# A change to a kernel

A Trainium2 kernel in raw Bass. Each change is traced through the code before it is run; then its result is given, and at the end why.

## The inputs

From the reference program:

~~~python
D_MODEL = 1024
BATCH = 1
SEQ = 128
DEPTH = 2
DEC_BATCH = 1
DEC_SEQ = 512
PAST_LEN = 128
GRID_W = 64
MIX_WIDTH = D_MODEL
CONV_CH = D_MODEL // 4
HYENA_CH = D_MODEL // 4
FOURIER_CH = D_MODEL // 4
HEAD_DIM = 64
N_Q_HEADS = (D_MODEL // 4) // HEAD_DIM
N_KV_HEADS = N_Q_HEADS // 2
Q_PER_KV = N_Q_HEADS // N_KV_HEADS
ATT_CH = N_Q_HEADS * HEAD_DIM
IN_COLS = 2 * CONV_CH + 3 * HYENA_CH + FOURIER_CH + (N_Q_HEADS + 2 * N_KV_HEADS) * HEAD_DIM
CONV_WIDTH = 31
SHORT_WIDTH = 3
HYENA_ORDER = 2
HYENA_EMB = 33
HYENA_FFN = 64
HYENA_DECAY_TARGET = 1e-2
HYENA_FAST_PCT = 0.3
HYENA_SLOW_PCT = 1.5
HYENA_SHIFT = 0.05
WINDOW = 128
ATT_BLOCK = 128
ROPE_BASE = 10000.0
N_GROUPS = 4
EXPERTS_PER_GROUP = 8
N_EXPERTS = N_GROUPS * EXPERTS_PER_GROUP
TOP_K = 2
D_EXPERT = 256
MOE_BLOCK = 256
N_MOD = 6
EPS = 1e-6
NEG_INF = -1e30
kernel_name = "hybrid_prefix_diffusion_trunk_step"
~~~

The reference program's inputs, by name, type and shape:

~~~text
x_prompt: float32 [1, 128, 1024]
x_sample: float32 [1, 512, 1024]
cache_k: float32 [1, 2, 128, 2, 64]
cache_v: float32 [1, 2, 128, 2, 64]
c: float32 [1, 1024]
c_ctx: float32 [1024]
ada_w: float32 [2, 1024, 6144]
ada_b: float32 [2, 6144]
norm1_g: float32 [2, 1024]
norm2_g: float32 [2, 1024]
w_in: float32 [2, 1024, 2048]
conv_dw_w: float32 [2, 31, 256]
conv_dw_b: float32 [2, 256]
conv_ln_g: float32 [2, 256]
conv_ln_b: float32 [2, 256]
hy_short_w: float32 [2, 3, 768]
hy_short_b: float32 [2, 768]
hy_fw1: float32 [2, 33, 64]
hy_fb1: float32 [2, 64]
hy_freq1: float32 [2, 64]
hy_fw2: float32 [2, 64, 64]
hy_fb2: float32 [2, 64]
hy_freq2: float32 [2, 64]
hy_fw3: float32 [2, 64, 1024]
hy_fb3: float32 [2, 1024]
hy_d: float32 [2, 2, 256]
attn_sink: float32 [2, 4]
w_out: float32 [2, 1024, 1024]
router_coarse_w: float32 [2, 1024, 4]
router_coarse_b: float32 [2, 4]
router_fine_w: float32 [2, 1024, 32]
router_fine_b: float32 [2, 32]
exp_gate: float32 [2, 32, 1024, 256]
exp_up: float32 [2, 32, 1024, 256]
exp_down: float32 [2, 32, 256, 1024]
norm_f_g: float32 [1024]
~~~

## The kernel

This version passes the check below. Parts that the changes do not touch are left out, as marked.

~~~python
import numpy as np
import concourse.bass as bass
from concourse import mybir
from contextlib import ExitStack
F32 = mybir.dt.float32
I32 = mybir.dt.int32
U32 = mybir.dt.uint32
ALU = mybir.AluOpType
ACT = mybir.ActivationFunctionType
AX = mybir.AxisListType
P = 128
D = 1024
KC = D // P
# ... lines 14 to 16 left out
DEPTH = 2
# ... lines 18 to 24 left out
NG, EPG, NE, FE = 4, 8, 32, 256
# ... lines 26 to 31 left out
HALF = D // 2
# ... lines 33 to 35 left out
NSTAT = NE - 2 * SLOTS
# ... lines 37 to 89 left out
def trunk(nc, io, out):
    ctx = ExitStack()
    with ctx:
# ... lines 93 to 119 left out
        ident, ones, mean_c, tri, mask_l, mask_r = [sq[:, i, :] for i in range(6)]
# ... lines 121 to 125 left out
        grow = sb("grow", [P, DEPTH, HALF])
# ... lines 127 to 192 left out
        fabs = [at(work, 3712, 2, 2, CH), at(work, 4096, 2, 2, CH)]
# ... lines 194 to 199 stand in the diff
        rtmp = at(work, 3072, 2, HALF)
# ... lines 201 to 212 left out
        gu_units = [[(0, 1), (3, 4), (6, 7)], [(0, 1), (3, 4), (6, 7), (9, 10)]]
# ... lines 214 to 239 left out
        before = kept(NT + 1, NE)
# ... lines 241 to 267 left out
        ps = ctx.enter_context(nc.psum_tensor("ps", [P, 8, 512], F32))
        G_dram = nc.dram_tensor("g_scratch", (DEPTH, 2, 2, 2, HALF), F32, kind="Internal").ap()
# ... lines 270 to 284 left out
        a_used = sem("a_used")
        row_ev = sem("row_ev")
        ada_t = sem("ada_t")
        mods_ok = sem("mods_ok")
# ... lines 289 to 356 left out
        hy_inv = sem("hy_inv")
        hy_zn = sem("hy_zn")
        gate_out = sem("gate_out")
# ... lines 360 to 413 left out
        per_layer = {s.num: n for s, n in (
            (a_used, 24), (row_ev, 3), (ada_t, 3), (mods_ok, 8), (par_ev, 3),
# ... lines 416 to 425 left out
            (hy_y, 6), (hy_inv, 4), (hy_zn, 4),
            (gate_out, 64), (gate_in, 32), (wo_mm, 10), (x_mid, 20), (hs_mm, 10), (hs_ev, 10),
            (hs_st[0], 48), (hs_st[1], 32), (ro_mm, 5), (ro_lg, 2), (ro_sub, 2), (ro_exp, 2), (ro_oh, 1), (ro_rank, 1), (ro_tab, 1),
            (ro_1h, 2), (ro_tm, 1), (ro_tok, 1), (ro_w, 1),
            (xg_in[0], 8 * NSTAT), (xg_in[1], 8 * NSTAT), (y_out[0], 8 * NSTAT - 16), (y_out[1], 8 * NSTAT - 16),
            (xt_mm, NSTAT), (xe_ok, NSTAT), (g_mm, NSTAT), (sg_ok, NSTAT), (hm_ok, NSTAT), (ht_mm, NSTAT),
            (he_ok, NSTAT), (y_mm, NSTAT), (ye_ok, NSTAT),
            *((s, 16) for s in yc_in), (yc_first, 5), (yc_sum, 10), (x_new, 5))}
        def nth(l, s, n):
            return per_layer[s.num] * l + n
        CONV_U, FOUR_U, ATT_U, HY_U, OUT_U = 0, 2, 3, 5, 8
# ... lines 437 to 443 stand in the diff
            return n % len(gu_units[l])
# ... lines 445 to 450 left out
        def gu_count(l, n):
            q = gu_slot(l, n)
            return w_count(l, OUT_U + q) + 32 * uses(l, gu_units, q, n + 1)
        def dn_count(l, n):
# ... lines 455 to 466 stand in the diff
            return before_[-1] + 1 if before_ else 0
# ... lines 468 to 489 left out
        def _(sp):
# ... lines 491 to 493 left out
            def ada_piece(p):
                l, b, k = p // 24, p % 24 // 8, p % 8
                if a_free(p):
                    sp.wait_ge(a_used, a_free(p))
                sp.dma_start(abuf(p, UNIT), io["ada_w"][l].rearrange("(p k) n -> p k n", k=KC)[:, k, UNIT * b:UNIT * (b + 1)]) \
                    .then_inc(a_sem(p), 16)
            def in_unit(l, j):
# ... lines 501 to 504 left out
                elif j == 6:
                    sp.wait_ge(fo_x, nth(l, fo_x, 5))
                elif j == 7:
# ... lines 508 to 513 stand in the diff
                if j == 0:
                    sp.wait_ge(at_mm, nth(l, at_mm, 5))
                else:
                    sp.wait_ge(hy_u, nth(l, hy_u, 2 * j + 1))
                if j == 3:
                    w = io["w_out"][l][3 * CH:4 * CH, :].rearrange("(g r d) n -> g d r n", g=2, r=2)
                    for g in range(2):
                        sp.dma_start(wbuf(OUT_U + j, 2, D)[g * HD:(g + 1) * HD], w[g]).then_inc(w_full[j % 4], 16)
                    return
                w = io["w_out"][l].rearrange("(i p) n -> p i n", p=P)
                sp.dma_start(wbuf(OUT_U + j, 2, D), w[:, 2 * j:2 * j + 2, :]).then_inc(w_full[j % 4], 16)
# ... lines 525 to 527 left out
            def half_turns(l):
                sp.wait_ge(at_ev, nth(l, at_ev, 6))
# ... lines 530 to 541 stand in the diff
            table(sq, "sq", const_in)
            sp.dma_start(X[:, 0:4, :], io["x_sample"][0].rearrange("(t p) d -> p t d", p=P)).then_inc(x_in, 16)
# ... lines 544 to 546 left out
            for p in range(8):
                ada_piece(p)
            for l in range(DEPTH):
# ... lines 550 to 552 left out
                    for dst, name in ((mix_p, "mix_p"), (mix_c, "mix_c"), (mix_s, "mix_s")):
                        table(dst, name, tab_in)
# ... lines 555 to 560 stand in the diff
                    for dst, name in ((rope, "rope"), (inv_p, "inv_p"), (iota, "iota")):
                        table(dst, name, tab_in)
                    for p in range(8, 18):
                        ada_piece(p)
# ... lines 565 to 568 left out
                if l == 0:
                    for p in range(18, 23):
                        ada_piece(p)
# ... lines 572 to 602 stand in the diff
                    sp.dma_start(units[u_], up[e]).then_inc(done, 16)
                def down_in(n, e, done):
                    sp.dma_start(units[dn_units[l][dn_slot(l, n)]], down[e]).then_inc(done, 16)
                def gate_up_next(n):
                    gate_up_in(n, l * NE + n, gu_sem(l, n) if n < NSTAT else d_wg[n % SLOTS])
                def down_next(n):
                    down_in(n, l * NE + n, dn_sem(l, n) if n < NSTAT else d_wd[n % SLOTS])
                gate = io["exp_gate"].rearrange("l e (p k) f -> (l e) p (k f)", k=KC)
                up = io["exp_up"].rearrange("l e (p k) f -> (l e) p (k f)", k=KC)
                down = io["exp_down"].rearrange("l e (p k) f -> (l e) p (k f)", k=2)
                ahead_g, ahead_d = len(gu_units[l]), len(dn_units[l])
# ... lines 614 to 624 stand in the diff
                if l:
                    sp.wait_ge(hs_mm, nth(l, hs_mm, 10))
                    gate_up_next(3)
                for n in range(NSTAT + SLOTS - ahead_d):
                    if n + ahead_d == NSTAT and l > 0:
                        sp.wait_ge(over_clear, l)
                    if n + ahead_g < NSTAT + SLOTS:
# ... lines 632 to 636 left out
                turns = sp.value_load(nturn[0:1, 0:1], min_val=SLOTS, max_val=(NBLK - NSTAT) // SLOTS)
                with sp.Fori(1, turns) as j:
                    for s in range(SLOTS):
                        e = sp.value_load(ebi[0:1, bass.ds(j * SLOTS + (s + NSTAT), 1)], min_val=0, max_val=NE - 1)
                        sp.wait_ge(d_g, j * SLOTS + (s - 1))
                        gate_up_in(NSTAT + s, l * NE + e, d_wg[s])
                        sp.wait_ge(d_y, j * SLOTS + (s - 1))
                        down_in(NSTAT + s, l * NE + e, d_wd[s])
# ... lines 645 to 650 left out
                    sp.wait_ge(d_yout[s], turns * 16 + 16)
# ... lines 652 to 660 stand in the diff
                    sp.sem_inc(over_clear)
# ... lines 662 to 668 left out
        def _(pool):
# ... lines 670 to 705 left out
            pool.memset(grow[:, :, :], 0.0).then_inc(set_up, 1)
            pool.memset(epsc[:, :], EPS).then_inc(set_up, 1)
            pool.wait_ge(set_up, 2)
            for l in range(DEPTH):
                for r0, name in ((0, "ada_b"), (6 * KC, "norm1_g"), (7 * KC, "norm2_g")):
                    src = io[name][l].rearrange("(r p) -> r p", p=P)
                    pool.dma_start(nbrow[l][r0:r0 + src.shape[0], :], src).then_inc(cond_in, 16)
# ... lines 713 to 721 left out
            pool.wait_ge(mods_ok, 3)
# ... lines 723 to 729 left out
            for l in range(DEPTH):
# ... lines 731 to 743 left out
                if l + 1 < DEPTH:
                    pool.wait_ge(kv_out, 32 * (l + 1))
                    pool.wait_ge(hy_zn, nth(l, hy_zn, 4))
# ... lines 747 to 762 left out
                for n in range(NSTAT):
# ... lines 764 to 766 left out
                    if n + SLOTS == NSTAT and l > 0:
                        pool.wait_ge(over_clear, l)
                    gather_rows(s, tabs[:, 0, n + SLOTS:n + SLOTS + 1], xg_in[s] if n + SLOTS < NSTAT else d_xg[s])
                    pool.wait_ge(ye_ok, nth(l, ye_ok, n + 1))
                    scatter_rows(s, tabs[:, 1, n:n + 1], y_out[s] if n + SLOTS < NSTAT else d_yout[s])
# ... lines 772 to 776 left out
                turns = pool.value_load(nturn[0:1, 0:1], min_val=SLOTS, max_val=(NBLK - NSTAT) // SLOTS)
                with pool.Fori(0, turns) as j:
                    for s in range(SLOTS):
# ... lines 780 to 783 left out
                        pool.tensor_copy(icol[:, s, 0:1], tabs[:, 0, bass.ds(j * SLOTS + (SLOTS + s + NSTAT), 1)])
                        pool.tensor_copy(icol[:, s, 1:2], tabs[:, 1, bass.ds(j * SLOTS + (s + NSTAT), 1)]).then_inc(d_ic, 1)
# ... lines 786 to 804 left out
        def _(pe):
            mm = nc.tensor.matmul
            tr = nc.tensor.transpose
            def ada(p):
                l, b, k = p // 24, p % 24 // 8, p % 8
                if k == 0 and p:
                    pe.wait_ge(row_ev, 3 * l + b)
                    pe.wait_ge(mods_ok, nth(l, mods_ok, (0, 3, 5)[b]))
                pe.wait_ge(a_sem(p), a_count(p))
                w = abuf(p, UNIT)
                for g in range(4):
                    last = mm(ps[32 * g:32 * g + 32, 5, :], c_act[:, k, :], w[:, 512 * g:512 * g + 512],
                              start=(k == 0), stop=(k == KC - 1))
                last.then_inc(a_used, 1)
            def ada_columns(l, b):
                pe.wait_ge(row_ev, 3 * l + b + 1)
                if b:
# ... lines 822 to 831 stand in the diff
                pe.wait_ge(fpar_in, 128 * (l + 1))
                tr(ps[0:FFN, b + 1, LP:LP + 4], frow[:, :], ident[0:4, 0:4])
# ... lines 834 to 875 left out
            def small_parameters(l):
# ... lines 877 to 879 left out
                for c in range(2):
                    tr(ps[:, b, c * ROWS:(c + 1) * ROWS], prm[:, c * P:(c + 1) * P], ident[0:ROWS, 0:ROWS])
                mm(ps[:, b, 104:144], ones[0:1, :], brow[:, :], start=True, stop=True)
                tr(ps[:, b, 144:272], ckv[:, 0, :], ident).then_inc(hy_lay, 1)
            def columns_of_x(l, n, t, banks):
                e = norm_event(l, n, t)
                pe.wait_ge(xn_ok, e + 1)
                rows = ycomb[t][:, 1, :] if l and n == 0 else xn[t % 2]
                for q in range(2):
                    for i in range(4):
                        k, dst = 4 * q + i, ps[:, banks[q], i * P:(i + 1) * P]
                        last = tr(dst, rows[:, k * P:(k + 1) * P], ident)
                    last.then_inc(n_mm, 1)
# ... lines 893 to 895 left out
            ada(0)
            filter_second(0)
            pe.wait_ge(cond_in, 224)
            for l in range(DEPTH):
                last = tr(ps[:, 4, 64 * l:64 * l + 64], nbrow[l], ident[0:64, 0:64])
            last.then_inc(ada_t, 1)
            for t in range(2):
                columns_of_x(0, 0, t, ((0, 1), (2, 3))[t % 2])
            ada(1)
# ... lines 905 to 907 left out
            for t in range(2, NT):
                pe.wait_ge(h_act, t - 1)
                pe.wait_ge(h_dve, t - 1)
                columns_of_x(0, 0, t, ((0, 1), (2, 3))[t % 2])
                filter_rows(0, 0, t)
                ada(t)
            filter_spectrum(0, 0, 0)
            ada(5)
            filter_spectrum(0, 0, 1)
            ada(6)
            filter_rest(0, 0)
            ada(7)
            ada_columns(0, 0)
            for l in range(DEPTH):
# ... lines 922 to 924 left out
                else:
                    pe.wait_ge(mods_ok, 3)
                pe.wait_ge(w_full[0], w_count(l, CONV_U))
                pe.wait_ge(w_full[1], w_count(l, CONV_U + 1))
                wc = [wbuf(CONV_U + h, 4, 512) for h in range(2)]
                for c in range(2):
                    for m in (2 + c, c):
                        for k in range(KC):
# ... lines 933 to 940 left out
                            place = 4 * (2 * c + (m < 2)) + k // 2
                            if l == 0 and k % 2 and 0 <= place - 1 < NT:
                                filter_rows(0, 1, place - 1)
                            elif l == 0 and k % 2 and place in (8, 10):
                                filter_spectrum(0, 1, place // 2 - 4)
                            elif l == 0 and k % 2 and place == 12:
# ... lines 947 to 952 stand in the diff
                w = wbuf(FOUR_U, KC, CH)
                pe.wait_ge(cv_glu, nth(l, cv_glu, 2))
                for t in range(NT):
# ... lines 956 to 966 stand in the diff
                for c in range(2):
                    for e in range(2):
# ... lines 969 to 972 left out
                        if l == 0:
                            ada(20 + 2 * c + e)
                for c in range(2):
                    mm(ps[:, 1 + c, 0:CH], fX[:, 4, c:CH:2], mix_p[:, 0, :], start=True, stop=True).then_inc(fo_a, 1)
                pe.wait_ge(w_full[3], w_count(l, ATT_U))
                pe.wait_ge(w_full[0], w_count(l, ATT_U + 1))
                wa = [wbuf(ATT_U + h, 4, 512) for h in range(2)]
                pe.wait_ge(fo_ae, nth(l, fo_ae, 6))
                for m, bank, col in ((0, 0, 0), (1, 1, 0), (2, 4, P)):
# ... lines 982 to 988 left out
                    if l == 0 and m == 0:
                        ada_columns(0, 2)
# ... lines 991 to 996 left out
                    last = mm(ps[:, 7, 0:256], hT[:, k, LS:T], wa[k // 4][:, k % 4, 256:512], start=(k == 0), stop=(k == KC - 1))
# ... lines 998 to 1004 stand in the diff
                        mm(ps[:, 3 + c, :], lhs, fA[:, c, q, 0:LS], start=(q == 0), stop=(q == 1))
# ... lines 1006 to 1013 left out
                for j in range(3):
                    pe.wait_ge(w_full[(HY_U + j) % 4], w_count(l, HY_U + j))
# ... lines 1016 to 1059 left out
                for i in range(NT):
                    lo, hi = max(i - 1, 0), min(i + 2, 4)
                    nk = 1 + hi - lo if i < 4 else 1
                    for h in range(4):
# ... lines 1064 to 1066 left out
                        for t in range(nk):
                            last = tr(ps[:, 4 + h % 2, t * P:(t + 1) * P], prob[:, h, t * P:(t + 1) * P], ident)
# ... lines 1069 to 1075 left out
                    for t in range(nk):
                        for kv in range(2):
                            if i == 4:
                                v = vtok[:, 4, kv * HD:(kv + 1) * HD]
                            elif t == 0:
# ... lines 1081 to 1089 left out
                for o in range(2):
                    for c in range(2):
                        if o:
                            pe.wait_ge(hy_zn, nth(l, hy_zn, c + 1))
                        for t in range(NT):
# ... lines 1095 to 1102 stand in the diff
                                  start=True, stop=True)
                    last.then_inc(hy_fz, 1)
                    for f in range(2):
                        for e in range(2):
                            for q in range(2):
                                for t in range(2):
                                    last = mm(ps[:, 2 * f + e, q * CH:(q + 1) * CH],
# ... lines 1110 to 1117 stand in the diff
                                if e == 0 and f == 0:
# ... lines 1119 to 1122 left out
                        for q in range(2):
# ... lines 1124 to 1131 stand in the diff
                    pe.wait_ge(w_full[j], w_count(l, OUT_U + j))
                wo = [wbuf(OUT_U + j, 2, D) for j in range(4)]
# ... lines 1134 to 1143 left out
                def rows_of_h(t):
                    for q in range(2):
                        for i in range(4):
                            last = tr(ps[:, 2 + q, i * P:(i + 1) * P], hT[:, 4 * q + i, t * P:(t + 1) * P], ident)
                        last.then_inc(hs_mm, 1)
                pe.wait_ge(par_in, 224 * (l + 1))
                if l == 0:
                    ada_columns(1, 0)
                for t in range(NT):
                    for h in range(2):
# ... lines 1154 to 1156 left out
                        for k in range(KC):
                            last = mm(ps[:, (4, 6, 7, 0)[n % 4], :], yT[:, k, t * P:(t + 1) * P],
# ... lines 1159 to 1174 stand in the diff
                            elif l == 0:
                                pe.wait_ge(mods_ok, nth(1, mods_ok, 3))
                            columns_of_x(l, 1, t - 1, (2, 3))
# ... lines 1178 to 1180 left out
                columns_of_x(l, 1, NT - 1, (7, 0))
# ... lines 1182 to 1196 left out
                def rows_in(s):
                    for k in range(4):
                        last = tr(ps[:, 0, k * P:(k + 1) * P], xg[:, s, k * P:(k + 1) * P], ident)
                    return last
                def gate_up(s, n):
                    w = [units[i].rearrange("p (k f) -> p k f", k=KC) for i in gu_units[l][gu_slot(l, n)]]
# ... lines 1203 to 1208 left out
                def hidden_in(s):
                    for k in range(2):
                        last = tr(ps[:, 2, k * BR:(k + 1) * BR], hid[BR:P, s, k:FE:2], ident[BR:P, BR:P])
# ... lines 1212 to 1221 left out
                for n in range(NSTAT):
# ... lines 1223 to 1226 left out
                    if l + 1 < DEPTH:
# ... lines 1228 to 1233 left out
                        elif n in (12, 13):
                            filter_spectrum(l + 1, 0, n - 12)
                        elif n == 14:
                            filter_rest(l + 1, 0)
                        elif 15 <= n < 15 + NT:
                            filter_rows(l + 1, 1, n - 15)
                        elif n in (20, 21):
                            filter_spectrum(l + 1, 1, n - 20)
                        elif n == 22:
                            filter_rest(l + 1, 1)
                        elif n == 24:
                            small_parameters(l + 1)
                    if n + 1 < NSTAT:
# ... lines 1247 to 1255 left out
                pe.wait_ge(ye_ok, nth(l, ye_ok, NSTAT))
                if l > 0:
                    pe.wait_ge(over_clear, l)
                turns = pe.value_load(nturn[0:1, 0:1], min_val=SLOTS, max_val=(NBLK - NSTAT) // SLOTS)
                pe.wait_ge(d_xg[0], 16)
                rows_in(0).then_inc(d_xt, 1)
                with pe.Fori(0, turns) as j:
                    for s in range(SLOTS):
# ... lines 1264 to 1266 left out
                        gate_up(s, NSTAT + s).then_inc(d_g, 1)
# ... lines 1268 to 1278 left out
                        down(s, NSTAT + s).then_inc(d_y, 1)
                pe.wait_ge(d_ye, turns * SLOTS + 1)
                if l + 1 < DEPTH:
# ... lines 1282 to 1284 left out
                    for t in range(NT):
                        e = norm_event(l + 1, 0, t)
# ... lines 1287 to 1293 stand in the diff
            def scaled_rows(l, n, t):
                act.wait_ge(st_dg, norm_event(l, n, t) + 1)
                rows = ycomb[t][:, 1, :] if l and n == 0 else xn[t % 2]
                A(rows, X[:, t, :], ACT.Copy, scale=stat[:, 2, n, t:t + 1]).then_inc(xn_ok, 1)
# ... lines 1298 to 1302 left out
            def modulate(l, n, t, bank):
                e = norm_event(l, n, t)
                g = 0 if t < 4 else 1
                act.wait_ge(n_mm, 2 * e + 1)
                for i in range(4):
                    last = A(hT[:, i, t * P:(t + 1) * P], ps[:, bank, i * P:(i + 1) * P], ACT.Identity,
                             scale=gain[:, l, n, i, g:g + 1], bias=mods[:, l, 2 * n, i, g:g + 1])
                last.then_inc(h_act, 1)
# ... lines 1311 to 1317 stand in the diff
            def filter_abs(l, o, t):
# ... lines 1319 to 1323 left out
            def filter_even(l, o, f):
# ... lines 1325 to 1328 left out
                A(ek[l][:, f, :, :], ps[:, FB, :].rearrange("p (q c) -> p q c", q=2), ACT.Copy).then_inc(hy_es, 1)
            def filter_store(l, o):
# ... lines 1331 to 1334 left out
                A(knew[:, :, 4, :], ps[:, FB, :].rearrange("p (q c) -> p q c", q=2), ACT.Copy).then_inc(hy_ke, 1)
# ... lines 1336 to 1346 left out
            def raw_rows(t):
                act.wait_ge(n_mm, 2 * t + 1)
                A(hT[:, 0:4, t * P:(t + 1) * P], ps[:, (0, 2)[t % 2], :].rearrange("p (k t) -> p k t", k=4), ACT.Copy).then_inc(h_act, 1)
# ... lines 1350 to 1371 left out
            ada_rows(0, 0)
            act.wait_ge(mods_ok, 3)
# ... lines 1374 to 1378 left out
            for l in range(DEPTH):
                for c in range(2):
# ... lines 1381 to 1383 left out
                    elif l == 0:
# ... lines 1385 to 1388 left out
                    act.wait_ge(cv_mm, nth(l, cv_mm, 2 * c + 1))
# ... lines 1390 to 1395 stand in the diff
                    ada_rows(0, 1)
                for t in range(NT):
                    act.wait_ge(fo_x, nth(l, fo_x, t + 1))
                    A(fX[:, t, :], ps[:, t, 0:CH], ACT.Copy).then_inc(fo_xe, 1)
                act.wait_ge(k_out, 32 * (l + 1))
                for c in range(2):
                    for e in range(2):
                        act.wait_ge(fo_a, nth(l, fo_a, 2 * c + e + 1))
                        A(feo[:, c, e, :, :], ps[:, (6, 7, 0, 3)[2 * c + e], :].rearrange("p (q t) -> p q t", q=2), ACT.Copy) \
                            .then_inc(fo_ae, 1)
                for c in range(2):
                    act.wait_ge(fo_a, nth(l, fo_a, 5 + c))
                    A(fA[:, c, :, LS:T], ps[:, 1 + c, 0:CH].rearrange("p (q t) -> p q t", q=2), ACT.Copy) \
                        .then_inc(fo_ae, 1)
                if l == 0:
                    ada_rows(0, 2)
                    act.wait_ge(ada_t, 3)
                for m in range(2):
                    act.wait_ge(at_mm, nth(l, at_mm, m + 1))
                    for (a, b), bank in ((GRP[0], m), (GRP[1], 2 + m)):
                        for h in range(2):
                            last = A(qraw[m * HD:(m + 1) * HD, h, a:b], ps[h * HD:(h + 1) * HD, bank, 0:b - a], ACT.Copy)
                        last.then_inc(at_ev, 1)
                act.wait_ge(at_mm, nth(l, at_mm, 3))
                A(kraw[:, 0:LS], ps[:, 4, :], ACT.Copy).then_inc(at_ev, 1)
                A(kraw[:, LS:T], ps[:, 2, P:2 * P], ACT.Copy).then_inc(at_ev, 1)
                act.wait_ge(at_mm, nth(l, at_mm, 4))
                A(vtok[:, 0:4, :], ps[:, 6, :].rearrange("p (t c) -> p t c", t=4), ACT.Copy).then_inc(at_ev, 1)
                act.wait_ge(at_mm, nth(l, at_mm, 5))
                A(vtok[:, 4, :], ps[:, 7, P:2 * P], ACT.Copy)
                A(kvo[:, :, :], ps[:, 7, 0:256].rearrange("p (q c) -> p q c", q=2), ACT.Copy).then_inc(at_ev, 1)
                for c in range(2):
                    act.wait_ge(fo_b, nth(l, fo_b, c + 1))
                    A(fm[:, c, 0:LS], ps[:, 3 + c, :], ACT.Copy)
                    A(fm[:, c, LS:T], ps[:, 5 + c, 0:LP], ACT.Copy).then_inc(fo_be, 1)
# ... lines 1431 to 1463 left out
                for i in range(NT):
                    nk = (3, 4, 4, 3, 1)[i]
                    for h in range(4):
# ... lines 1467 to 1469 left out
                        A(probT[:, h, 0:nk * P], ps[:, 4 + h % 2, 0:nk * P], ACT.Copy).then_inc(at_te, 1)
# ... lines 1471 to 1474 left out
                    A(yT[:, 6:8, i * P:(i + 1) * P], ps[:, 6, 0:2 * P].rearrange("p (q t) -> p q t", q=2), ACT.Copy) \
                        .then_inc(yd_ok, 1)
                for o in range(2):
                    for c in range(2):
                        act.wait_ge(hy_zt, nth(l, hy_zt, 2 * o + c + 1))
                        A(zs[:, 0:4, c * P:(c + 1) * P], ps[:, c, :].rearrange("p (t c) -> p t c", t=4), ACT.Copy)
                        A(zs[:, 4, c * P:(c + 1) * P], ps[:, 2 + c, 0:P], ACT.Copy).then_inc(hy_z, 1)
# ... lines 1482 to 1490 stand in the diff
                        if q == 0 and (l or t >= 2):
                            act.wait_ge(hs_st[t % 2], nth(l, hs_st[t % 2], 16 * (t // 2)))
                        A(htok[:, t % 2, :].rearrange("p (b k a) -> p k a b", b=KC, k=KC)[:, 4 * q:4 * q + 4, :, :],
                          ps[:, 2 + q, :].rearrange("p (k a b) -> p k a b", k=4, b=KC), ACT.Copy).then_inc(hs_ev, 1)
                    act.wait_ge(hs_ev, nth(l, hs_ev, 2 * t + 2))
                    act.dma_start(H_dram[t * P:(t + 1) * P, :], htok[:, t % 2, :]).then_inc(hs_st[t % 2], 16)
                for t in range(NT):
# ... lines 1498 to 1500 left out
                    statistics(l, 1, t, xn[t % 2])
# ... lines 1502 to 1512 stand in the diff
                act.wait_ge(ro_sub, nth(l, ro_sub, 2))
                A(emx[:, :], ediff[:, :], ACT.Exp).then_inc(ro_exp, 1)
                if l + 1 < DEPTH:
                    act.wait_ge(hy_zn, nth(l, hy_zn, 4))
# ... lines 1517 to 1520 left out
                def rows_out(s):
                    return A(xe[:, s, :, :], ps[:, 0, :].rearrange("p (k t) -> p k t", k=4), ACT.Copy)
                act.wait_ge(xt_mm, nth(l, xt_mm, 1))
                rows_out(0).then_inc(xe_ok, 1)
                for n in range(NSTAT):
# ... lines 1526 to 1528 left out
                    if n + 1 < NSTAT:
# ... lines 1530 to 1534 left out
                    A(ye[:, s, :], ps[:, 3, :], ACT.Copy).then_inc(ye_ok, 1)
                    if l + 1 < DEPTH:
                        if n == 3:
                            filter_sine(l + 1, 0)
                        elif n == 5:
                            filter_sine(l + 1, 1)
                        elif 6 <= n < 6 + NT:
                            filter_abs(l + 1, 0, n - 6)
                        elif n in (12, 13):
                            filter_even(l + 1, 0, n - 12)
                        elif n == 14:
                            filter_store(l + 1, 0)
                        elif 15 <= n < 15 + NT:
                            filter_abs(l + 1, 1, n - 15)
                        elif n in (20, 21):
                            filter_even(l + 1, 1, n - 20)
                        elif n == 22:
# ... lines 1552 to 1555 left out
                turns = act.value_load(nturn[0:1, 0:1], min_val=SLOTS, max_val=(NBLK - NSTAT) // SLOTS)
                act.wait_ge(d_xt, 1)
                rows_out(0).then_inc(d_xe, 1)
                with act.Fori(0, turns) as j:
                    for s in range(SLOTS):
# ... lines 1561 to 1566 left out
                        A(ye[:, s, :], ps[:, 3, :], ACT.Copy).then_inc(d_ye, 1)
# ... lines 1568 to 1571 left out
                def weigh(t):
                    act.wait_ge(yc_in[t], nth(l, yc_in[t], 16))
                    A(ycomb[t][:, 0, :], ycomb[t][:, 0, :], ACT.Copy, scale=wgt[0][:, t:t + 1]).then_inc(yc_first, 1)
                weigh(0)
                weigh(1)
                for t in range(NT + 2):
                    if t + 2 < NT:
                        weigh(t + 2)
# ... lines 1580 to 1586 stand in the diff
        @block.vector
        def _(dve):
# ... lines 1589 to 1602 left out
            def modulate(l, n, t, bank):
                e = norm_event(l, n, t)
                g = 0 if t < 4 else 1
                dve.wait_ge(n_mm, 2 * e + 2)
                for i in range(4):
                    last = V.tensor_scalar(hT[:, 4 + i, t * P:(t + 1) * P], ps[:, bank, i * P:(i + 1) * P],
                                           gain[:, l, n, 4 + i, g:g + 1], mods[:, l, 2 * n, 4 + i, g:g + 1], ALU.mult, ALU.add)
                last.then_inc(h_dve, 1)
            def add_bias(l, slot_, part, src):
                V.tensor_tensor(mods[:, l, slot_, :, :], src, bc(nb[:, l, part, :], 2), ALU.add).then_inc(mods_ok, 1)
            def norm_gain(l, n, ready):
# ... lines 1614 to 1625 stand in the diff
                    for part in range(2):
                        add_bias(l, part, part, src[:, 2 * part:2 * part + 2, :, 0:2])
                else:
                    src = ps[:, 5, 0:256].rearrange("p (q j r) -> p j q r", q=4, j=2)
                    add_bias(l, b + 1, b + 2, src[:, :, :, 0:2])
                if b != 1:
                    norm_gain(l, b // 2, 2 if b == 0 else 7)
# ... lines 1633 to 1707 left out
            conditioning(0, 0)
            for l in range(DEPTH):
# ... lines 1710 to 1729 left out
                    small_parameters(0)
# ... lines 1731 to 1738 stand in the diff
                                            prmT[:, c, R_DWB:R_DWB + 1], ALU.mult, ALU.add).then_inc(cv_tap, 1)
# ... lines 1740 to 1810 left out
                for o in range(2):
# ... lines 1812 to 1842 left out
                    for c in range(2):
                        dve.wait_ge(hy_inv, nth(l, hy_inv, 2 * o + c + 1))
# ... lines 1845 to 1850 left out
                        V.tensor_tensor(u[c], u[c], u[2 + 2 * o + c], ALU.mult).then_inc(hy_zn, 1)
# ... lines 1852 to 1859 left out
                def choose(a, b):
# ... lines 1861 to 1894 left out
                    if b == NT:
# ... lines 1896 to 1914 stand in the diff
                choose(EARLY, NT)
# ... lines 1916 to 1956 left out
                step(V.tensor_scalar(nturn[:, 1:2], cum[:, NE - 1:NE], float(NE - NSTAT + 1), None, ALU.add))
# ... lines 1958 to 1974 left out
                for n in range(NSTAT):
# ... lines 1976 to 1980 left out
                    if l + 1 < DEPTH:
                        if n == 2:
                            filter_sine(l + 1, 0)
                        elif n == 4:
                            filter_sine(l + 1, 1)
                        elif 6 <= n < 6 + NT:
# ... lines 1987 to 1989 left out
                        elif n in (12, 13):
                            filter_sums(l + 1, 0, n - 12)
                        elif n == 14:
                            filter_norm(l + 1, 0)
                        elif 15 <= n < 15 + NT:
                            filter_window(l + 1, 1, n - 15)
                        elif n in (20, 21):
                            filter_sums(l + 1, 1, n - 20)
                        elif n == 22:
                            filter_norm(l + 1, 1)
                        elif n == 24:
# ... lines 2001 to 2003 left out
                turns = dve.value_load(nturn[0:1, 0:1], min_val=SLOTS, max_val=(NBLK - NSTAT) // SLOTS)
# ... lines 2005 to 2014 left out
                for t in range(NT + 2):
# ... lines 2016 to 2024 left out
                    if t < NT:
                        dve.wait_ge(yc_sum, nth(l, yc_sum, 2 * t + 1))
# ... lines 2027 to 2033 stand in the diff
                            dve.wait_ge(tab_in, 160)
# ... lines 2035 to 2060 left out
~~~

## The check

Each version is built for the chip and then run in the instruction-level simulator with its race detector on. The run must end, and the outputs must be finite and agree with the reference within bounds. A version can fail by a data race, a semaphore race, a deadlock, NaN or inf, wrong values, a read of memory that it has not written, or a refusal by the build. The simulator fills memory that was never written with NaN and refuses most reads of bytes that still belong to an earlier tile.

## Change 1, to the kernel above

~~~diff
--- before.py
+++ after.py
@@ -194,6 +194,7 @@
         fsum = [at(work, 4736, 2, 2, CH), at(work, 5120, 2, 2, CH)]
         FB = 6
         adarow = at(work, 7168, HALF)
+        adarow_l = [adarow, grow[:, 0, :]]
         nbrow = [at(work, 5760 + l * P, P)[0:8 * KC, :] for l in range(DEPTH)]
         xn = [at(work, 2048, D), at(work, 6144, D)]
         g1b = at(work, 0, 2, D)
@@ -437,7 +438,8 @@
         def wbuf(j, *dims):
             return at(ring[:, j % 4, :], 0, *dims)
         def w_count(l, j):
-            return 16 * (2 + 3 * l + j // 4) + 16 * ((j % 4 == 3) * l + (j == OUT_U + 3)) + l * 32 * uses(0, gu_units, j % 4, NSTAT)
+            return 16 * (2 + 3 * l + j // 4) + 16 * ((j % 4 == 3) * l + (j == OUT_U + 3)) + l * 32 * uses(0, gu_units, j % 4, NSTAT) \
+                + 16 * l * apos[32:40].count(j % 4)
         def uses(l, slots, q, n):
             return len([i for i in range(n) if i % len(slots[l]) == q])
         def gu_slot(l, n):
@@ -455,12 +457,15 @@
             q = dn_slot(l, n)
             earlier = 16 * l * uses(0, dn_units, q, NSTAT) if q < SLOTS else 16 * apos.count(4)
             return earlier + 16 * uses(l, dn_units, q, n + 1)
-        apos = [(4, 5, 0, 1, 2, 3)[p] if p < 6 else 4 if 24 <= p < 32 else 4 + p % 2 for p in range(24 * DEPTH)]
+        apos = [(4, 5, 0, 1, 2, 3)[p] if p < 6 else 4 if 24 <= p < 32 or p >= 40 else 2 + p % 2 if p in (34, 35)
+                else 4 + p % 2 for p in range(24 * DEPTH)]
         def abuf(p, *dims):
             return at(ring[:, apos[p], :], 0, *dims)
         def a_sem(p):
             return w_full[apos[p]] if apos[p] < 4 else a_full[apos[p] - 4]
         def a_count(p):
+            if p >= 32 and apos[p] < 4:
+                return w_count(1, apos[p]) - 16 - 16 * apos[p:40].count(apos[p]) + 16
             return 16 * (apos[:p].count(apos[p]) + 1)
         def a_free(p):
             before_ = [n for n in range(p) if apos[n] == apos[p]]
@@ -508,6 +513,8 @@
                     sp.wait_ge(at_mm, nth(l, at_mm, 5))
                 elif l == 0:
                     sp.wait_ge(a_used, 3 + j)
+                elif j in (2, 3):
+                    sp.wait_ge(a_used, 33 + j)
                 w = io["w_in"][l].rearrange("(k p) n -> p k n", p=P)
                 sp.dma_start(wbuf(j, k1 - k0, n), w[:, k0:k1, lo:lo + n]).then_inc(w_full[j % 4], 16)
             def out_unit(l, j):
@@ -530,12 +537,12 @@
                 sp.wait_ge(cv_glu, nth(l, cv_glu, 2))
                 for b in range(4):
                     sp.dma_start(qkrot[32 * b:32 * b + 32, :, :], qkraw[32 * (b ^ 1):32 * (b ^ 1) + 32, :, 0:LS]).then_inc(at_rot, 16)
-            def gates_out(l):
-                sp.wait_ge(mods_ok, nth(l, mods_ok, 8))
-                for r in range(2):
-                    for g in range(2):
-                        sp.dma_start(G_dram[l, r, g], grow[64 * r + g:64 * r + 64:32, l, :]).then_inc(gate_out, 16)
+            def gates_out(l, r):
+                sp.wait_ge(mods_ok, nth(l, mods_ok, (5, 8)[r]))
+                for g in range(2):
+                    sp.dma_start(G_dram[l, r, g], grow[64 * r + g:64 * r + 64:32, l, :]).then_inc(gate_out, 16)
             def gate_rows(l, r, dst):
+                sp.wait_ge(gate_out, nth(l, gate_out, 32 * r + 32))
                 src = G_dram[l, r].rearrange("(a g) h c -> a (g h c)", a=1).to_broadcast([P, 2 * D])
                 sp.dma_start(dst.rearrange("p g d -> p (g d)"), src).then_inc(gate_in, 16)
             table(feat, "feat", const_in)
@@ -555,6 +562,8 @@
                 in_unit(l, 2)
                 in_unit(l, 3)
                 if l > 0:
+                    ada_piece(38)
+                    ada_piece(39)
                     table(mix_s, "mix_s", tab_in)
                     table(inv_s, "inv_s", tab_in)
                 if l == 0:
@@ -572,31 +581,24 @@
                 in_unit(l, 6)
                 if l == 0:
                     ada_piece(23)
-                    ada_piece(24)
+                ada_piece(24 + 16 * l)
                 half_turns(l)
                 in_unit(l, 7)
                 out_unit(l, 0)
                 out_unit(l, 1)
                 out_unit(l, 2)
-                gates_out(l)
+                gates_out(l, 0)
                 sp.wait_ge(hy_u, nth(l, hy_u, 7))
                 spectra(l, 0)
                 out_unit(l, 3)
-                if l == 0:
-                    ada_piece(25)
-                    ada_piece(26)
+                ada_piece(25 + 16 * l)
+                ada_piece(26 + 16 * l)
                 sp.wait_ge(hy_y, nth(l, hy_y, 3))
                 spectra(l, 1)
-                if l == 0:
-                    for p in range(27, 33):
-                        ada_piece(p)
+                for p in range(27, 32):
+                    ada_piece(p + 16 * l)
                 sp.wait_ge(hy_y, nth(l, hy_y, 6))
-                sp.wait_ge(gate_out, nth(l, gate_out, 64))
                 gate_rows(l, 0, g1b)
-                if l == 0:
-                    sp.wait_ge(hy_zn, nth(l, hy_zn, 4))
-                    for p in range(33, 48):
-                        ada_piece(p)
                 def gate_up_in(n, e, done):
                     g, u_ = gu_units[l][gu_slot(l, n)]
                     sp.dma_start(units[g], gate[e]).then_inc(done, 16)
@@ -614,11 +616,13 @@
                 sp.wait_ge(hy_inv, nth(l, hy_inv, 4))
                 gate_up_next(2)
                 if l:
+                    sp.wait_ge(a_used, 24 * DEPTH)
                     down_next(2)
                 sp.wait_ge(wo_mm, nth(l, wo_mm, 10))
                 gate_up_next(0)
                 down_next(0)
-                sp.wait_ge(a_used, 24 * DEPTH)
+                gates_out(l, 1)
+                sp.wait_ge(a_used, 32 + 16 * l)
                 gate_up_next(1)
                 down_next(1)
                 gate_rows(l, 1, g2b)
@@ -652,9 +656,13 @@
                 yrow = Y_dram.rearrange("(t p k) d -> t p (k d)", p=P, k=TOPK)
                 for t in range(NT):
                     sp.dma_start(ycomb[t].rearrange("p k d -> p (k d)"), yrow[t]).then_inc(yc_in[t], 16)
+                    if l + 1 < DEPTH and t:
+                        ada_piece(31 + t)
                 if l + 1 < DEPTH:
                     in_unit(l + 1, 0)
                     in_unit(l + 1, 1)
+                    ada_piece(36)
+                    ada_piece(37)
                 if l + 1 < DEPTH:
                     sp.wait_ge(over_done, 4 * (l + 1))
                     sp.sem_clear(over_range)
@@ -822,10 +830,10 @@
                     pe.wait_ge(mods_ok, nth(l, mods_ok, (0, 4, 6)[b]))
                 for q in range(4):
                     if b == 0:
-                        last = tr(ps[:, (4, 2)[l], q * P:(q + 1) * P], adarow[:, q * P:(q + 1) * P], ident)
+                        last = tr(ps[:, (4, 2)[l], q * P:(q + 1) * P], adarow_l[l if b else 0][:, q * P:(q + 1) * P], ident)
                     else:
                         r = 64 if b == 1 else 0
-                        last = tr(ps[:, 5, 64 * q:64 * q + 64], adarow[r:r + 64, q * P:(q + 1) * P], ident[r:r + 64, r:r + 64])
+                        last = tr(ps[:, 5, 64 * q:64 * q + 64], adarow_l[l if b else 0][r:r + 64, q * P:(q + 1) * P], ident[r:r + 64, r:r + 64])
                 last.then_inc(ada_t, 1)
             def filter_first(l):
                 b = FB
@@ -947,6 +955,8 @@
                                 filter_rest(0, 1)
                             if l == 0 and k % 4 == 3:
                                 ada(8 + place // 2)
+                            elif l and k == KC - 1 and place in (3, 7):
+                                ada(38 + place // 4)
                 if l == 0:
                     small_parameters(0)
                 pe.wait_ge(w_full[2], w_count(l, FOUR_U))
@@ -956,11 +966,10 @@
                     for k in range(KC):
                         last = mm(ps[:, t, 0:CH], hT[:, k, of_tile(t)], w[:, k, :], start=(k == 0), stop=(k == KC - 1))
                     last.then_inc(fo_x, 1)
-                    if l == 0:
-                        if t == 0:
-                            ada_columns(0, 1)
-                        else:
-                            ada(15 + t)
+                    if t == 0:
+                        ada_columns(l, 1)
+                    elif l == 0:
+                        ada(15 + t)
                 pe.wait_ge(tab_in, 112 + 32 * l)
                 pe.wait_ge(par_ev, 3 * (l + 1))
                 pe.wait_ge(fo_xe, nth(l, fo_xe, 5))
@@ -998,7 +1007,7 @@
                 last.then_inc(at_mm, 1)
                 pe.wait_ge(fo_ac, nth(l, fo_ac, 4))
                 pe.wait_ge(at_ev, nth(l, at_ev, 8))
-                pe.wait_ge(mods_ok, 8 * (l + 1))
+                pe.wait_ge(mods_ok, nth(l, mods_ok, (8, 5)[l]))
                 for c in range(2):
                     for q in range(2):
                         lhs = mix_c[:, c, q * P:(q + 1) * P]
@@ -1095,8 +1104,7 @@
                             bank, col = (c, t * P) if t < 4 else (2 + c, 0)
                             last = tr(ps[:, bank, col:col + P], u[c][:, of_tile(t)], ident)
                         last.then_inc(hy_zt, 1)
-                    if l == 0:
-                        ada(24 + 4 * o)
+                    ada(24 + 16 * l + 4 * o)
                     pe.wait_ge(hy_z, nth(l, hy_z, 2 * (o + 1)))
                     for q in range(2):
                         last = mm(ps[:, 4, q * CH:(q + 1) * CH], fwd_p[:, 0, q * LP:(q + 1) * LP], zs[:, 4, :],
@@ -1110,8 +1118,7 @@
                                               fwd_s[:, 2 * e + t, q * CH + f * P:q * CH + (f + 1) * P], zs[:, 2 * e + t, :],
                                               start=(t == 0), stop=(t == 1))
                         last.then_inc(hy_fz, 1)
-                    if l == 0:
-                        ada(25 + 4 * o)
+                    ada(25 + 16 * l + 4 * o)
                     for c in range(2):
                         for e in range(2):
                             for f in range(2):
@@ -1124,8 +1131,7 @@
                             last = mm(ps[:, (4, 3)[c], 0:P], yspec[:, q, 4, c * P:(c + 1) * P], inv_p[:, q, :],
                                       start=(q == 0), stop=(q == 1))
                         last.then_inc(hy_inv, 1)
-                        if l == 0:
-                            ada(26 + 4 * o + c)
+                        ada(26 + 16 * l + 4 * o + c)
                 pe.wait_ge(hy_zn, nth(l, hy_zn, 4))
                 pe.wait_ge(ya_ok, nth(l, ya_ok, 4))
                 for j in range(4):
@@ -1159,16 +1165,8 @@
                                       wo[k // 2][:, k % 2, h * HALF:(h + 1) * HALF], start=(k == 0), stop=(k == KC - 1))
                             if k == KC - 1:
                                 last.then_inc(wo_mm, 1)
-                            if l == 0 and k % 4 == 3:
-                                place = 2 * n + k // 4
-                                if 1 <= place <= 8:
-                                    ada(31 + place)
-                                elif place == 9:
-                                    ada_columns(1, 1)
-                                elif 10 <= place <= 17:
-                                    ada(30 + place)
-                                elif place == 18:
-                                    ada_columns(1, 2)
+                        if l and n == 0:
+                            ada_columns(1, 2)
                         if h == 0 and t >= 1:
                             if t >= 2:
                                 pe.wait_ge(hs_ev, nth(l, hs_ev, 2 * (t - 1)))
@@ -1287,7 +1285,9 @@
                         if t >= 2:
                             pe.wait_ge(h_act, e - 1)
                             pe.wait_ge(h_dve, e - 1)
-                        columns_of_x(l + 1, 0, t, ((4, 5), (6, 7))[t % 2])
+                        columns_of_x(l + 1, 0, t, ((0, 1), (2, 3))[t % 2])
+                        for p in ((), (32,), (33, 34), (35,), (36, 37))[t]:
+                            ada(p)
         @block.scalar
         def _(act):
             A = nc.scalar.activation
@@ -1311,7 +1311,7 @@
             def ada_rows(l, b):
                 act.wait_ge(a_used, 24 * l + 8 * b + 8)
                 r0, r1 = ((0, P), (64, P), (0, 64))[b]
-                A(adarow[r0:r1, :], ps[r0:r1, 5, :], ACT.Copy).then_inc(row_ev, 1)
+                A(adarow_l[l if b else 0][r0:r1, :], ps[r0:r1, 5, :], ACT.Copy).then_inc(row_ev, 1)
             def filter_sine(l, n):
                 act.wait_ge(hy_phase, 2 * l + n + 1)
                 A((h1, h2)[n][l][0:FFN, :], fa_[l][0:FFN, :], ACT.Sin).then_inc(hy_sine, 1)
@@ -1390,6 +1390,8 @@
                     A(sig[:, c, 0:LS], ps[:, 2 + c, :], ACT.Sigmoid).then_inc(cv_sig, 1)
                 if l == 0:
                     filter_store(0, 1)
+                else:
+                    ada_rows(1, 1)
                 act.wait_ge(cv_mm, nth(l, cv_mm, 4))
                 A(sig[:, :, LS:T], ps[:, 4, 2 * P:4 * P].rearrange("p (c t) -> p c t", c=2), ACT.Sigmoid).then_inc(cv_sig, 1)
                 if l == 0:
@@ -1482,9 +1484,8 @@
                     for f in range(2):
                         act.wait_ge(hy_fz, nth(l, hy_fz, 3 * o + 2 + f))
                         A(ez[:, f, :, :], ps[:, 2 * f, :].rearrange("p (q c) -> p q c", q=2), ACT.Copy).then_inc(hy_ez, 1)
-                if l == 0:
-                    act.wait_ge(hy_inv, nth(l, hy_inv, 4))
-                    ada_rows(1, 0)
+                act.wait_ge(hy_inv, nth(l, hy_inv, 4))
+                ada_rows(1, 2 * l)
                 def store_rows(t):
                     for q in range(2):
                         act.wait_ge(hs_mm, nth(l, hs_mm, 2 * t + q + 1))
@@ -1502,11 +1503,9 @@
                     scaled_rows(l, 1, t)
                     if t:
                         store_rows(t - 1)
-                    if l == 0 and t == 1:
-                        ada_rows(1, 1)
+                    if t == 0:
+                        act.wait_ge(mods_ok, nth(l, mods_ok, 8))
                     modulate(l, 1, t, 2 if t < NT - 1 else 7)
-                    if l == 0 and t == 3:
-                        ada_rows(1, 2)
                 store_rows(NT - 1)
                 act.wait_ge(ro_sub, nth(l, ro_sub, 1))
                 A(gexp[:, :, :], gt[:, :, :], ACT.Exp).then_inc(ro_exp, 1)
@@ -1580,7 +1579,7 @@
                     if l + 1 < DEPTH and 1 <= t <= NT:
                         scaled_rows(l + 1, 0, t - 1)
                     if l + 1 < DEPTH and t >= 2:
-                        modulate(l + 1, 0, t - 2, (4, 6)[t % 2])
+                        modulate(l + 1, 0, t - 2, (0, 2)[t % 2])
                     if t < NT:
                         act.wait_ge(x_new, nth(l, x_new, t + 1))
                         statistics(l + 1, 0, t, ycomb[t][:, 1, :])
@@ -1614,12 +1613,14 @@
                 dve.wait_ge(mods_ok, nth(l, mods_ok, ready))
                 V.scalar_tensor_tensor(out=gain[:, l, n, :, :], in0=mods[:, l, 2 * n + 1, :, :], scalar=1.0,
                                        in1=bc(nb[:, l, 6 + n, :], 2), op0=ALU.add, op1=ALU.mult).then_inc(mods_ok, 1)
+            def gate_row(l, b):
+                r0 = 0 if b == 1 else 64
+                dve.wait_ge(a_used, 24 * l + 8 * b + 8)
+                V.tensor_tensor(grow[r0:r0 + 64, l, :], grow[r0:r0 + 64, l, :], ps[r0:r0 + 64, 5, :], ALU.add) \
+                    .then_inc(mods_ok, 1)
             def conditioning(l, b):
-                if b:
-                    r0 = 0 if b == 1 else 64
-                    dve.wait_ge(a_used, 24 * l + 8 * b + 8)
-                    V.tensor_tensor(grow[r0:r0 + 64, l, :], grow[r0:r0 + 64, l, :], ps[r0:r0 + 64, 5, :], ALU.add) \
-                        .then_inc(mods_ok, 1)
+                if b and (l, b) != (1, 2):
+                    gate_row(l, b)
                 dve.wait_ge(ada_t, 3 * l + b + 2)
                 if b == 0:
                     src = ps[:, (4, 2)[l], :].rearrange("p (q j r) -> p j q r", q=4, j=4)
@@ -1731,8 +1732,8 @@
                 dve.wait_ge(cv_glu, nth(l, cv_glu, 2))
                 dve.wait_ge(par_ev, 3 * (l + 1))
                 for j in range(TAPS):
-                    if l == 0 and j in (3, 18):
-                        conditioning(0, 1 if j == 3 else 2)
+                    if j == 3 or j == 18 and l == 0:
+                        conditioning(l, 1 if j == 3 else 2)
                     for c in range(2):
                         if j == 0:
                             V.tensor_scalar(acc[:, c, :], glu[:, c, j:j + CONV], prmT[:, c, j:j + 1],
@@ -1896,19 +1897,19 @@
                         last.then_inc(ro_oh, 1)
                 V.memset(both[:, NT, :], 0.0)
                 step(V.memset(before[:, 0, :], 0.0))
+                if l:
+                    gate_row(1, 2)
                 dve.wait_ge(gate_in, nth(l, gate_in, 16))
                 for t in range(NT):
                     if t == NT - 1:
                         choose(0, EARLY)
                     residual(t, 0)
-                    if l == 0 and t == 0:
-                        conditioning(1, 0)
-                    if l == 0 and t == 2:
-                        conditioning(1, 1)
+                    if t == 0:
+                        conditioning(1, 2 * l)
+                    if t == 1:
+                        dve.wait_ge(mods_ok, nth(l, mods_ok, 8))
                     if t:
                         modulate(l, 1, t - 1, 3)
-                    if l == 0 and t == 4:
-                        conditioning(1, 2)
                     residual(t, 1)
                     root(l, 1, t).then_inc(st_dg, 1)
                 modulate(l, 1, NT - 1, 0)
@@ -2027,7 +2028,7 @@
                         V.tensor_tensor(ycomb[t][:, 0, :], ycomb[t][:, 0, :], g2b[:, t // 4, :], ALU.mult).then_inc(yc_sum, 1)
                     if l + 1 < DEPTH:
                         if t >= 2:
-                            modulate(l + 1, 0, t - 2, (5, 7)[t % 2])
+                            modulate(l + 1, 0, t - 2, (1, 3)[t % 2])
                     elif 1 <= t <= NT:
                         i = t - 1
                         if i == 0:
~~~

### Trace

1. Hunks in order.
- `adarow_l` adds `grow[:, 0, :]` as the layer-1 row buffer.
- `w_count` adds 16 per piece of 32..39 in a weight slot.
- `apos`: 32, 36, 38 in slot 4; 33, 37, 39 in slot 5; 34 in 2; 35 in 3; 40..47 in 4. `a_count` gets a special case.
- `in_unit` (j 2, 3, layer 1) waits `a_used` 35, 36.
- `gates_out` is split by r; `gate_rows` waits `gate_out`.
- SP moves pieces 32..47 to the layer-0 tail and layer 1, with new `a_used` waits.
- PE: `ada_columns` buffer; ada(38), ada(39) in CONV; ada_columns(1, 1) in FOUR; `mods_ok` 13; 40..47 in hyena; ada_columns(1, 2) at n == 0; tail columns in banks 0..3; 32..37 in the tail.
- ACT: `ada_rows` moved, `mods_ok` wait, modulate banks 0, 2.
- DVE: `gate_row` split off, conditioning moved, modulate banks 1, 3.

2. Do the weight counts agree? `w_full[2]` in layer 0 gets piece 4, units 2, 6, 10: 64, plus 32u for u gate/up loads. Piece 34 makes 80+32u. `a_count(34)` = w_count(1,2) - 16 - 16 + 16, and w_count(1,2) = 80 + 32u + 16, so 80+32u. For `w_full[3]`: piece 5, units 3, 7, and unit 11 twice, 80; piece 35 makes 96. The formula gives 80+16+16-16 = 96. Unit 3 then needs 112, which `w_count(1,3)` gives. Layer 0 is multiplied by l = 0 and stays. `gu_count(1, n)` goes through `w_count` and inherits the added 16.

3. Can a load overwrite a slot in use? `a_free`: 32→32, 33→24, 34→5, 35→6, 36→33, 37→34, 38→37, 39→38, 40→39, 41→41, ..., 47→47. For 34 and 35 the value 5 or 6 says nothing of the layer-0 experts, but the load comes after `sp.wait_ge(d_yout[s], turns * 16 + 16)`, so the last scatters, and the matmuls behind them, are over. Unit 2 of layer 1 waits `33 + j` = 35, after ada(34); unit 3 waits 36, after ada(35). Where `ycomb` and `units` lie is left out, so an overlap of `ycomb` with slots 4, 5 cannot be judged from the print.

4. Does PE run the pieces in order, and can SP feed them? The tail loop gives t=1: 32; t=2: 33, 34; t=3: 35; t=4: 36, 37. SP issues 32..35 between `yrow` loads without stalling; 36 needs `a_used` 33, met at t=2 by ada(32) already run at t=1. All `yc_in` loads precede it, so ACT and DVE can produce `xn_ok`. CONV: k = 7 gives place 3 (c=0, m=2) and 7 (c=0, m=0): ada(38), ada(39). SP issues them after units 2 and 3, whose waits were met in the tail. CONV c=0 needs units 0, 1 only. No cycle there.

5. Hyena of layer 1: 40 (o=0), 41, 42, 43, then 44, 45, 46, 47, mirroring 24..31. SP issues 40 after unit 6, 41 and 42 after `out_unit(l, 3)`, 43..47 after `hy_y` 3. Piece 41 needs ada(40), which follows `hy_zt`; none of that needs a later SP command. `sp.wait_ge(a_used, 24 * DEPTH)` before `down_next(2)` is met by ada(47), after the last `hy_inv`. It also keeps a down load on `a_full[0]` from meeting a piece's wait early.

6. Semaphore numbers. `mods_ok`: layer 0 ends at 8; conditioning(1, 0) gives 11; gate_row(1, 1) 12, its bias 13; gate_row(1, 2) 14, bias 15, gain 16. Ada(32) waits 11 and `row_ev` 4; both come in layer 0's output stage. Ada(40) waits 13 and 5. ada_columns(1, 1) waits `row_ev` 5 and 12; ada_columns(1, 2) waits 6 and 14. `ada_t` counts one for the bias transpose, then five blocks: 6 and 7 match `3 * l + b + 2`.

7. Is there a wait cycle around ada_columns(1, 1)? PE at FOUR t=0 needs DVE's gate_row at tap j=3 and ACT's `ada_rows(1, 1)`. DVE needs `a_used` 40, already past CONV; ACT needs `cv_mm` and 40, also past. DVE then waits `ada_t` 6, which PE supplies. The second: PE at n = 0 needs 14. DVE raises that before `gate_in`, and ACT raises `row_ev` 6 after `hy_inv` 4. DVE's conditioning(1, 2) comes after residual(0, 0), needing only the first output group. The cycle does not exist.

8. Bank 5 over the long group 32..39. Tail transposes moved to banks 0..3, and CONV and FOUR leave bank 5 alone, as the layer-0 pieces 8..19 run there too. Fourier writes `ps[:, 5 + c]` and attention uses `4 + h % 2`; PE first waits `mods_ok` 13, after the DVE read of the transposed columns. ACT reads partitions 64..127 while DVE reads 0..63 for b=1, and the reverse for b=2. The Trainium skill's PSUM page says that different quadrants of one bank may be accessed together. The transposes then wait for both engines.

9. Banks 0..3 in the tail: could the last dynamic rows still be in bank 0? `columns_of_x` waits `xn_ok`, which ACT raises after its loop copies in its own strict FIFO, and `d_ye` covers bank 3 and its predecessors. ACT reads (0, 2)[t % 2], DVE (1, 3)[t % 2], matching `((0, 1), (2, 3))`. From t=2 PE waits `h_act`, `h_dve`. The layer-1 opening waits are left out in part, but CONV needs all of `hT`.

10. `grow[:, 0, :]` as scratch: rows 64..127 hold layer 0's r=1 gate, rows 0..63 its r=0 gate. Were those DMAs done? `gate_rows(0, 1)` waits `gate_out` 64, and its `g2b` feeds `yc_sum`, then `x_new`, which ACT waits on before layer 1. Layer 1's gates live in `grow[:, 1, :]`, so scratch and gates do not meet. Transposes read 64..127 for b=1 and 0..63 for b=2, exactly the halves ACT wrote.

11. Split gates: `gates_out(l, 0)` waits 5 of 8 and increments 32; `gate_rows(l, 0)` waits 32 before the second pair is issued. `gates_out(l, 1)` waits 8, then 64. In layer 1 it needs 16, raised at output tile 0, before `wo_mm` 10 could complete its bank reuse. No early count is possible.

12. Removed waits: `hy_zn` guarded pieces 33..47, no longer there. `a_used` 48 in layer 0 becomes 32, and 24..31 are all that slot 4 holds then. Norm-2 gain in layer 1: ACT waits 16 at t == 0, DVE at t == 1 before its first modulate. Norm-1 gain (11) reaches ACT through PE's wait on `nth(1, mods_ok, 3)` and `n_mm`.

13. Weighing: no printed line breaks. The riskiest new access is the load of 32..35 into ring slots after the experts, closed by `d_yout` apart from the hidden placement of `ycomb`; next is ACT's write into `grow[:, 0, :]`, closed by `gate_out` 64 ahead of `g2b`. The forecast is that the version will pass.

Verdict before the run: it passes the check (chance of passing: 77 in 100).

### Result

The version passed the check. It also gave the right result on a Trainium2 chip.

## Why change 1 passed

A near version failed with a semaphore race:

~~~text
SemaphoreRace: PE (I-4731) waits for semaphore $112 a_full0 >= 464, which can be met by SP (I-479) (incremented it to 464) and also by SP (I-486) (incremented it to 480): on hardware the wait may pass after either.
~~~

From that version to this one:

~~~diff
--- before.py
+++ after.py
@@ -617,4 +617,5 @@
                 gate_up_next(2)
                 if l:
+                    sp.wait_ge(a_used, 24 * DEPTH)
                     down_next(2)
                 sp.wait_ge(wo_mm, nth(l, wo_mm, 10))
~~~

The weakest place is the switch of `a_full[0]` from parameter pieces to expert weights. `apos` puts 29 pieces in slot 4: 0, the nine even ones from 6 to 22, 24..31, 32, 36, 38 and 40..47. So `a_count(47)` is 16 × 29 = 464, the value in the message. The first layer-1 down load counted by `16 * apos.count(4)` takes it to 480, likely SP's I-486, with I-479 likely piece 47's load.

The earlier `sp.wait_ge(hy_inv, nth(l, hy_inv, 4))` does not cover piece 47. PE raises the last `hy_inv` before it reaches `ada(26 + 16 * l + 4 * o + c)`, which is `ada(47)` for o = c = 1. The near version could therefore issue `down_next(2)` while PE still had to meet 464. The Trainium skill's DMA page explains the hazard: two loads in flight on one semaphore can fill a count before the first has fully landed.

`sp.wait_ge(a_used, 24 * DEPTH)` needs 48, which only `ada(47)` supplies, so the 464 wait has passed before the next increment. It cannot cycle, because `ada_piece` issues 43..47 earlier on SP. The rule is the message's, and the skill page gives the chip's reason.

The trace in hindsight. The forecast was right. Step 5 decided it: it named `sp.wait_ge(a_used, 24 * DEPTH)` and said it "keeps a down load on `a_full[0]` from meeting a piece's wait early", which the near version's message confirms. It did not compute the 464 and 480.

Step 6 is false in "then five blocks": `ada_columns` runs six times, so `ada_t` ends at 1 + 6 = 7, and the block for (1, 1) brings it to 6. Its two waits, 6 and 7, are right.

Step 3 left the placement of `ycomb` against slots 4 and 5 open, since those lines are left out. The pass settles that doubt for the checker, and the right result on the chip agrees.

To carry over. When parameter loads and later weight loads share one DMA semaphore, check that the later load's issuer waits for the consumer of the last earlier load, or for the full count of the earlier loads themselves, not merely for a signal the consumer's engine raises just before it.
